# A change to a kernel

A Trainium2 kernel in Tile. Each change is traced through the code before it is run; then its result is given, and at the end why.

## The inputs

From the reference program:

~~~python
D_MODEL = 1024
BATCH = 1
SEQ = 256
DEPTH = 2
HEAD_DIM = 64
ROT_DIM = HEAD_DIM // 4
ROPE_THETA = 500000.0
DIFF_HEADS = 4
DIFF_VDIM = 2 * HEAD_DIM
SB_HEADS = 8
MOBA_HEADS = 8
MOBA_BLOCK = 256
MOBA_TOPK = 3
MOBA_Q_CHUNK = 64
Q_BLOCK = 128
FFN_DIM = 2816
NORM_EPS = 1e-6
DIFF_QK_W = DIFF_HEADS * 2 * HEAD_DIM
DIFF_W = DIFF_HEADS * DIFF_VDIM
SB_W = SB_HEADS * HEAD_DIM
MOBA_W = MOBA_HEADS * HEAD_DIM
IN_SIZES = (DIFF_QK_W, DIFF_QK_W, DIFF_W, SB_W, SB_W, SB_W, MOBA_W, MOBA_W, MOBA_W, D_MODEL, D_MODEL, D_MODEL)
IN_W = 3 * (DIFF_QK_W + DIFF_QK_W // 2) + 3 * SB_W + 3 * MOBA_W - 3 * (DIFF_QK_W // 2) + 3 * D_MODEL - 3 * DIFF_QK_W + DIFF_QK_W * 2 + DIFF_W
kernel_name = "hybrid_diff_stickbreak_moba_macaron"
_drawn_inputs = setup_inputs
def setup_inputs(seed: int = 0) -> dict:
    key = jax.random.key(seed)
    ks = jax.random.split(key, 24)
    f32 = jnp.float32
    def nrm(k, shape, fan_in):
        return jax.random.normal(k, shape, f32) * (fan_in ** -0.5)
    def gain(k, shape):
        return 1.0 + 0.02 * jax.random.normal(k, shape, f32)
    L, D = DEPTH, D_MODEL
    return {
        "x": jax.random.normal(ks[0], (BATCH, SEQ, D), f32),
        "w_in": nrm(ks[1], (L, D, IN_W), D),
        "w_diff_o": nrm(ks[2], (L, DIFF_W, D), DIFF_W),
        "w_sb_o": nrm(ks[3], (L, SB_W, D), SB_W),
        "w_moba_o": nrm(ks[4], (L, MOBA_W, D), MOBA_W),
        "w_out": nrm(ks[5], (L, D, D), D),
        "lam_q1": 0.1 * jax.random.normal(ks[6], (L, HEAD_DIM), f32),
        "lam_k1": 0.1 * jax.random.normal(ks[7], (L, HEAD_DIM), f32),
        "lam_q2": 0.1 * jax.random.normal(ks[8], (L, HEAD_DIM), f32),
        "lam_k2": 0.1 * jax.random.normal(ks[9], (L, HEAD_DIM), f32),
        "diff_norm_g": gain(ks[10], (L, DIFF_VDIM)),
        "ffn1_wg": nrm(ks[11], (L, D, FFN_DIM), D),
        "ffn1_wu": nrm(ks[12], (L, D, FFN_DIM), D),
        "ffn1_wd": nrm(ks[13], (L, FFN_DIM, D), FFN_DIM),
        "ffn2_wg": nrm(ks[14], (L, D, FFN_DIM), D),
        "ffn2_wu": nrm(ks[15], (L, D, FFN_DIM), D),
        "ffn2_wd": nrm(ks[16], (L, FFN_DIM, D), FFN_DIM),
        "g_ffn1_pre": gain(ks[17], (L, D)),
        "g_ffn1_post": gain(ks[18], (L, D)),
        "g_mix_pre": gain(ks[19], (L, D)),
        "g_mix_post": gain(ks[20], (L, D)),
        "g_ffn2_pre": gain(ks[21], (L, D)),
        "g_ffn2_post": gain(ks[22], (L, D)),
    }
def setup_inputs(seed=0):
    import zlib
    import numpy as np
    out = dict(_drawn_inputs(seed))
    spreads = {}
    factors = {'lam_q2': 3.227,
     'diff_norm_g': 3.524,
     'g_ffn1_post': 3.798,
     'g_mix_post': 2.82,
     'g_ffn2_pre': 4.358,
     'g_ffn2_post': 18.982}
    for name, (base, spread) in spreads.items():
        noise = np.random.default_rng([zlib.crc32(name.encode()), seed]).standard_normal(out[name].shape)
        drawn = base * np.exp(spread * noise) if base else spread * noise
        out[name] = __import__('jax').numpy.asarray(drawn.astype(out[name].dtype))
    for name, factor in factors.items():
        out[name] = (out[name] * factor).astype(out[name].dtype)
    return out
~~~

## The kernel

This version passes the check below.

~~~python
import math
from contextlib import ExitStack
import concourse.bass as bass
import concourse.tile as tile
from concourse import mybir
from concourse._compat import with_exitstack
F32 = mybir.dt.float32
F32R = mybir.dt.float32r
BF16 = mybir.dt.bfloat16
AF = mybir.ActivationFunctionType
ALU = mybir.AluOpType
AX = mybir.AxisListType
PSUM = bass.MemoryType.PSUM
P = 128
D = 1024
KD = D // P
SEQ = 256
NT = SEQ // P
L = 2
FF = 2816
FC = 256
NFC = FF // FC
HEADS = 8
HD = 64
ROT = 16
EPS = 1e-6
BIG = 1.0e30
BLK = 2048
FFN_BLKS = 3 * NFC
IN_CHUNKS = 15
MIX_BLKS = 2 * IN_CHUNKS + 6 + 4
LAYER_BLKS = 2 * FFN_BLKS + MIX_BLKS
LAG = 4
AHEAD = 2
W_BUFS = 6
RAW_BUFS = 2
SPLIT = 1024
RAMP = 4
TICK = 2
C_ID, C_MS, C_MZ, C_TRI, C_ONE, C_ROPE = 0, 128, 256, 384, 512, 640
C_W = C_ROPE + NT * 2 * ROT
class Stream:
    def __init__(self, nc, wall, raw, wp):
        self.nc, self.wall, self.raw, self.wp = nc, wall, raw, wp
        self.raws, self.ready = {}, {}
        self.n = 0
    def load(self, i):
        nc = self.nc
        if i not in self.raws:
            w = self.raws[i] = self.raw.tile([P, BLK], F32, tag="raw", name=f"raw{i}")
            step = BLK // 2 if i == 0 else BLK
            for c in range(0, BLK, step):
                nc.sync.dma_start(w[:, c:c + step], self.wall[i, :, c:c + step])
        return self.raws[i]
    def upto(self, j):
        nc = self.nc
        while self.n < min(j, L * LAYER_BLKS):
            i = self.n
            w = self.load(i)
            hi = self.wp.tile([P, BLK], F32R, tag="whi", name=f"whi{i}")
            lo = self.wp.tile([P, BLK], F32R, tag="wlo", name=f"wlo{i}")
            for c in range(0, BLK, SPLIT):
                c = slice(c, c + SPLIT)
                nc.scalar.activation(hi[:, c], w[:, c], AF.Copy)
                nc.vector.tensor_sub(lo[:, c], w[:, c], hi[:, c].bitcast(F32))
            self.ready[i] = (hi, lo)
            self.n += 1
    def get(self, j):
        self.upto(j + 1)
        return self.ready[j]
@with_exitstack
def trunk(ctx: ExitStack, tc, x, wall, gpre, gpost, lamv, dgain, cst, out):
    nc = tc.nc
    cp = ctx.enter_context(tc.tile_pool(name="const", bufs=1))
    raw = ctx.enter_context(tc.tile_pool(name="raw", bufs=RAW_BUFS))
    wp = ctx.enter_context(tc.tile_pool(name="w", bufs=W_BUFS))
    sp = ctx.enter_context(tc.tile_pool(name="act", bufs=2))
    ps = ctx.enter_context(tc.tile_pool(name="ps", bufs=2, space=PSUM))
    warm = cp.tile([P, 1], F32, tag="warm", name="warm")
    nc.gpsimd.memset(warm, 0.0)
    nc.scalar.activation(warm, warm, AF.Silu)
    xs = [cp.tile([P, D], F32, tag=f"x{t}", name=f"x{t}") for t in range(NT)]
    for h in (0, D // 2):
        nc.sync.dma_start(xs[0][:, h:h + D // 2], x[:P, h:h + D // 2])
    ident = cp.tile([P, P], F32, tag="ident", name="ident")
    nc.scalar.dma_start(ident, cst[:, C_ID:C_ID + P])
    gains = {}
    def gain(kind, i):
        if (kind, i) not in gains:
            src = gpre if kind == "pre" else gpost
            g = sp.tile([P, D], F32, tag="gain", name=f"g{kind}{i}", bufs=2)
            nc.sync.dma_start(g, bass.AP(tensor=src.tensor, offset=src.offset + i * D,
                                         ap=[[0, P], [1, D]]))
            gains[kind, i] = g
        return gains[kind, i]
    gain("pre", 0)
    w = Stream(nc, wall, raw, wp)
    w.load(0)
    nc.sync.dma_start(xs[1], x[P:, :])
    w.load(1)
    cs = sp.tile([P, C_W], F32, tag="mg", name="cs", bufs=2)
    nc.sync.dma_start(cs, cst)
    lv = sp.tile([P, L, 4, HD], F32, tag="mg", name="lv", bufs=2)
    nc.sync.dma_start(lv, bass.AP(tensor=lamv.tensor, offset=lamv.offset,
                                  ap=[[0, P], [1, L * 4 * HD]]))
    dg = cp.tile([P, L], F32, tag="dg", name="dg")
    nc.sync.dma_start(dg, dgain)
    nhalf = cp.tile([P, 4], F32, tag="nhalf", name="nhalf")
    nc.gpsimd.memset(nhalf, -0.5)
    def rstd_of(ssq, n, k, scale, name, tag="rstd"):
        r = sp.tile([P, k], F32, tag=tag, name=name, bufs=4)
        nc.gpsimd.tensor_scalar(r, ssq, scale ** -2 / n, EPS * scale ** -2, op0=ALU.mult, op1=ALU.add)
        nc.gpsimd.tensor_tensor(r, r, nhalf[:, :k], op=ALU.pow)
        return r
    def sumsq(src, n, name):
        junk = sp.tile([P, n], F32, tag="t4", name=name + "j", bufs=4)
        s = sp.tile([P, 1], F32, tag="ssq", name=name + "s", bufs=4)
        nc.scalar.activation(junk, src, AF.Square, accum_out=s)
        return s
    side, waiting = [], []
    def tick():
        for task in waiting:
            if next(task, side) is side:
                side.remove(task)
        waiting.clear()
    def start(task):
        next(task)
        side.append(task)
        return task
    def finish(task):
        for _ in task:
            pass
    def pair(nk, name, tag, bufs):
        return [sp.tile([P, nk, P], F32R, tag=tag + c, name=name + c, bufs=bufs) for c in "hl"]
    def split_T(src, dst, a, n, name):
        hi, lo = (d[:, a:a + n] for d in dst)
        pt = ps.tile([P, 4, P], F32, tag="tr", name=name)
        for k in range(n):
            nc.tensor.transpose(pt[:, k, :], src[:, (a + k) * P:(a + k + 1) * P], ident)
        nc.scalar.activation(hi, pt[:, :n], AF.Copy)
        nc.vector.tensor_sub(lo, pt[:, :n], hi.bitcast(F32))
    def split_T_later(src, dst, a, n, name):
        yield
        split_T(src, dst, a, n, name)
    def prenorm(t, i, name):
        xg = sp.tile([P, D], F32, tag="t4", name=name + "g", bufs=4)
        nc.vector.tensor_mul(xg, xs[t], gain("pre", i))
        r = rstd_of(sumsq(xs[t], D, name), D, 1, 1.0, name + "r", "rpre")
        yield
        xT = pair(KD, name + "T", "xT", NT)
        for a in (0, 4):
            split_T(xg, xT, a, 4, f"{name}p{a}")
        yield
        return xT, r
    def postnorm(t, acc, i, scale, name):
        ssq = sumsq(acc, D, name)
        r = rstd_of(ssq, D, 1, scale, name + "r")
        y = sp.tile([P, D], F32, tag="t4", name=name + "y", bufs=4)
        nc.vector.scalar_tensor_tensor(y, acc, r, gain("post", i), op0=ALU.mult, op1=ALU.mult)
        nc.vector.tensor_add(xs[t], xs[t], y)
    def mm3(o, xT, k, wblk, kk, width, first, last):
        xh, xl = xT
        wh, wl = (b.rearrange("p (k n) -> p k n", n=width) for b in wblk)
        banks = range(0, width, 512)
        for n in banks:
            nc.tensor.matmul(o[:, n:n + 512], xh[:, k, :], wh[:, kk, n:n + 512],
                             start=first, stop=False)
            nc.tensor.matmul(o[:, n:n + 512], xh[:, k, :], wl[:, kk, n:n + 512],
                             start=False, stop=False)
        for n in banks:
            nc.tensor.matmul(o[:, n:n + 512], xl[:, k, :], wh[:, kk, n:n + 512],
                             start=False, stop=last)
    def proj(o, xT, j, nhb):
        for hb in range(nhb):
            wb = w.get(j + hb)
            for kk in range(4):
                mm3(o, xT, 4 * hb + kk, wb, kk, 512, hb == 0 and kk == 0,
                    hb == nhb - 1 and kk == 3)
                if kk == TICK:
                    tick()
            if hb < nhb - 1:
                yield
    def wide(acc, xT, k0, j, first, last):
        wb = w.get(j)
        for kk in range(2):
            mm3(acc, xT, k0 + kk, wb, kk, D, first and kk == 0, last and kk == 1)
            if kk == TICK // 2:
                tick()
    def ffn(t, l, which, j):
        nm = f"f{l}{which}{t}"
        xT, r = yield from prenorm(t, 3 * l + (0 if which == 0 else 2), nm)
        acc = ps.tile([P, D], F32, tag="acc", name=nm + "acc")
        hs = {}
        def down(c):
            wide(acc, hs.pop(c), 0, jd[c], c == 0, c == NFC - 1)
        ju, jd, n = {}, {}, j
        for c in range(NFC):
            ju[c] = n
            n += 2
            if c:
                jd[c - 1] = n
                n += 1
        jd[NFC - 1] = n
        for c in range(NFC):
            gu = ps.tile([P, 512], F32, tag="gu", name=f"{nm}gu{c}")
            yield from proj(gu, xT, ju[c], 2)
            s = sp.tile([P, FC], F32, tag="tok", name=f"{nm}s{c}", bufs=4)
            nc.scalar.activation(s, gu[:, :FC], AF.Silu, scale=r)
            h = sp.tile([P, FC], F32, tag="tok", name=f"{nm}h{c}", bufs=4)
            nc.vector.scalar_tensor_tensor(h, gu[:, FC:], r, s, op0=ALU.mult, op1=ALU.mult)
            hs[c] = pair(FC // P, f"{nm}hT{c}", "mT", 4)
            start(split_T_later(h, hs[c], 0, FC // P, f"{nm}hp{c}"))
            yield
            if c:
                down(c - 1)
                yield
        down(NFC - 1)
        postnorm(t, acc, 3 * l + (0 if which == 0 else 2), 0.5, nm + "o")
    rope_t = cp.tile([P, NT * 2 * ROT], F32, tag="rope", name="rope_t")
    rope = rope_t.rearrange("p (t k r) -> p t k r", t=NT, k=2)
    ident_b = cp.tile([P, P], BF16, tag="identb", name="ident_b")
    mask_s = cp.tile([P, P], BF16, tag="masks", name="mask_s")
    mask_z = cp.tile([P, P], BF16, tag="maskz", name="mask_z")
    tri = cp.tile([P, 2, P], F32R, tag="tri", name="tri")
    lam = cp.tile([P, L], F32, tag="lam", name="lam")
    lsum = cp.tile([P, L, 2], F32, tag="lsum", name="lsum")
    def constants():
        nc.vector.tensor_copy(rope_t, cs[:, C_ROPE:C_W])
        nc.vector.tensor_copy(ident_b, ident)
        for m, c in ((mask_s, C_MS), (mask_z, C_MZ)):
            nc.vector.tensor_copy(m, cs[:, c:c + P])
        nc.vector.tensor_copy(tri, cs[:, C_TRI:C_TRI + 2 * P].rearrange("p (a b) -> p a b", a=2))
        lprod = sp.tile([P, L, 2, HD], F32, tag="tok", name="lprod", bufs=4)
        nc.vector.tensor_mul(lprod, lv[:, :, 0:4:2, :], lv[:, :, 1:4:2, :])
        nc.vector.tensor_reduce(lsum, lprod, axis=AX.X, op=ALU.add)
        nc.scalar.activation(lsum, lsum, AF.Exp)
        linit = [0.8 - 0.6 * math.exp(-0.3 * l) for l in range(L)]
        for l in range(L):
            nc.vector.scalar_tensor_tensor(lam[:, l:l + 1], lsum[:, l, 0:1], linit[l], lsum[:, l, 1:2],
                                           op0=ALU.add, op1=ALU.subtract)
            nc.vector.tensor_scalar(dg[:, l:l + 1], dg[:, l:l + 1], 1.0 - linit[l], None, op0=ALU.mult)
    kT, vS = {}, {}
    def rotate(src, t, name):
        s = src.rearrange("p (h d) -> p h d", d=HD)
        cc = rope[:, t, 0, None, :].to_broadcast([P, HEADS, ROT])
        sn = rope[:, t, 1, :]
        h = ROT // 2
        a = sp.tile([P, HEADS, ROT], F32, tag="rot", name=name + "ra", bufs=4)
        b = sp.tile([P, HEADS, ROT], F32, tag="rot", name=name + "rb", bufs=4)
        nc.vector.tensor_mul(a, s[:, :, :ROT], cc)
        nc.vector.tensor_mul(b[:, :, :h], s[:, :, h:ROT], sn[:, None, :h].to_broadcast([P, HEADS, h]))
        nc.vector.tensor_mul(b[:, :, h:], s[:, :, :h], sn[:, None, h:].to_broadcast([P, HEADS, h]))
        nc.vector.tensor_add(s[:, :, :ROT], a, b)
    def heads_T(dst, o, t, scale, rot, name, tag, bufs):
        tok = sp.tile([P, 512], F32, tag="tok", name=name + "tok", bufs=4)
        nc.scalar.activation(tok, o, AF.Copy, scale=scale)
        if rot:
            rotate(tok, t, name)
        r = sp.tile([P, 4, P], F32, tag=tag, name=name, bufs=bufs)
        dst.append(r)
        yield
        pt = ps.tile([P, 4, P], F32, tag="tr", name=name + "p")
        for k in range(4):
            nc.tensor.transpose(pt[:, k, :], tok[:, k * P:(k + 1) * P], ident)
        nc.scalar.activation(r, pt, AF.Copy)
    def head(a, h):
        return a[(h % 2) * HD:(h % 2 + 1) * HD, h // 2, :]
    def groups(t):
        per = 8 // (t + 1)
        return [range(g * per, (g + 1) * per) for g in range(t + 1)]
    def softmax(t, mixer, qT, ms, name):
        nk, n = (t + 1) * P, len(ms) // 2
        s = ps.tile([P, 2, n, nk], F32, tag="acc", name=name + "S")
        for b in range(2):
            nc.tensor.matmul(s[:, b, :, t * P:], ident_b, mask_s[:, None, :].to_broadcast([P, n, P]),
                             start=True, stop=False, skip_group_check=True)
        for i, m in enumerate(ms):
            for kb in range(t + 1):
                nc.tensor.matmul(s[:, i % 2, i // 2, kb * P:(kb + 1) * P], head(qT, m),
                                 head(kT[mixer, kb], m),
                                 start=False, stop=True, skip_group_check=True)
        mn = sp.tile([P, 2, n], F32, tag="mn", name=name + "m")
        nc.vector.tensor_reduce(mn, s, axis=AX.X, op=ALU.min)
        e = sp.tile([P, 2, n, nk], F32, tag="t4", name=name + "e", bufs=4)
        sm = sp.tile([P, 2, n], F32, tag="sm", name=name + "s")
        for i in range(2 * n):
            b, i = i % 2, i // 2
            nc.scalar.activation(e[:, b, i, :], s[:, b, i, :], AF.Exp, bias=mn[:, b, i:i + 1],
                                 scale=-1.0, accum_out=sm[:, b, i:i + 1])
        r = sp.tile([P, 2, n], F32, tag="rs", name=name + "r")
        nc.vector.reciprocal(r, sm)
        return e, r
    def maps_T(e, cols, t, name):
        pt = ps.tile([P, 4, P], F32, tag="tr", name=name + "p")
        blocks = [(a, kb) for a in cols for kb in range(t + 1)]
        for n, (a, kb) in enumerate(blocks):
            nc.tensor.transpose(pt[:, n, :], e[:, a % 2, a // 2, kb * P:(kb + 1) * P], ident)
        r = sp.tile([P, 4, P], F32, tag="tok", name=name, bufs=4)
        nc.scalar.activation(r[:, :len(blocks)], pt[:, :len(blocks)], AF.Copy)
        return {b: r[:, n, :] for n, b in enumerate(blocks)}
    def diff_attention(y, t, l, qT, name):
        yield
        po = sp.tile([P, 4, P], F32, tag="tok", name=name + "o", bufs=4)
        for g, ms in enumerate(groups(t)):
            e, r = softmax(t, "a", qT, ms, f"{name}g{g}")
            yield
            n = len(ms) // 2
            lr = sp.tile([P, n], F32, tag="lr", name=f"{name}lr{g}")
            nc.vector.tensor_scalar(lr, r[:, 1, :], lam[:, l:l + 1], None, op0=ALU.mult)
            for i in range(n):
                nc.vector.tensor_scalar(e[:, 1, i, :], e[:, 1, i, :], lr[:, i:i + 1], None,
                                        op0=ALU.mult)
                nc.vector.scalar_tensor_tensor(e[:, 0, i, :], e[:, 0, i, :], r[:, 0, i:i + 1],
                                               e[:, 1, i, :], op0=ALU.mult, op1=ALU.subtract)
            yield
            wT = maps_T(e, range(0, 2 * n, 2), t, f"{name}T{g}")
            yield
            pa = ps.tile([P, n, P], F32, tag="tr", name=f"{name}a{g}")
            for i in range(n):
                h = ms[0] // 2 + i
                for kb in range(t + 1):
                    nc.tensor.matmul(pa[:, i, :], wT[2 * i, kb], vS["a", kb][:, h * P:(h + 1) * P],
                                     start=kb == 0, stop=kb == t, skip_group_check=True)
            nc.scalar.activation(po[:, ms[0] // 2:ms[0] // 2 + n, :], pa, AF.Copy)
            yield
        sq = sp.tile([P, 4, P], F32, tag="tok", name=name + "sq", bufs=4)
        nc.scalar.activation(sq, po, AF.Square)
        ssq = sp.tile([P, 4], F32, tag="ssq4", name=name + "ssq")
        nc.vector.tensor_reduce(ssq, sq, axis=AX.X, op=ALU.add)
        rs = rstd_of(ssq, P, 4, 1.0, name + "rs")
        nc.vector.tensor_mul(po, po, rs[:, :, None].to_broadcast([P, 4, P]))
        yield
        pt = ps.tile([P, 4, P], F32, tag="tr", name=name + "at")
        for h in range(4):
            nc.tensor.transpose(pt[:, h, :], po[:, h, :], ident)
        nc.scalar.activation(y[0], pt, AF.Copy, scale=dg[:, l:l + 1])
        nc.vector.scalar_tensor_tensor(y[1], pt, dg[:, l:l + 1], y[0].bitcast(F32), op0=ALU.mult,
                                       op1=ALU.subtract)
    def moba_attention(y, t, qT, name):
        yield
        for g, ms in enumerate(groups(t)):
            e, r = softmax(t, "c", qT, ms, f"{name}g{g}")
            yield
            n = len(ms)
            for i in range(n):
                eh = e[:, i % 2, i // 2, :]
                nc.vector.tensor_scalar(eh, eh, r[:, i % 2, i // 2:i // 2 + 1], None, op0=ALU.mult)
            yield
            pa = ps.tile([P, n // 2, P], F32, tag="gu", name=f"{name}a{g}")
            per = 4 // (t + 1)
            for c in range(n // per):
                cols = range(c * per, (c + 1) * per)
                pT = maps_T(e, cols, t, f"{name}T{g}{c}")
                yield
                for i in cols:
                    for kb in range(t + 1):
                        nc.tensor.matmul(head(pa, i), vS["c", kb][:, ms[i] * HD:(ms[i] + 1) * HD],
                                         pT[i, kb], start=kb == 0, stop=kb == t, skip_group_check=True)
            put(pa, y, ms)
    def put(pa, y, ms):
        c = slice(ms[0] // 2, ms[0] // 2 + len(ms) // 2)
        nc.scalar.activation(y[0][:, c, :], pa, AF.Copy)
        nc.vector.tensor_sub(y[1][:, c, :], pa, y[0][:, c, :].bitcast(F32))
    def stick_attention(y, t, qT, name):
        yield
        for g, ms in enumerate(groups(t)):
            nm = f"{name}g{g}"
            n = len(ms) // 2
            blocks = range(t + 1)
            z = ps.tile([P, 2, t + 1, n, P], F32, tag="acc", name=nm + "z")
            for b in range(2):
                nc.tensor.matmul(z[:, b, t], ident_b,
                                 mask_z[:, None, :].to_broadcast([P, n, P]), start=True, stop=False,
                                 skip_group_check=True)
            for kb in blocks:
                for i, h in enumerate(ms):
                    nc.tensor.matmul(z[:, i % 2, kb, i // 2, :], head(kT["b", kb], h), head(qT, h),
                                     start=False, stop=True, skip_group_check=True)
            a = sp.tile([P, 2, t + 1, n, P], F32, tag="t4", name=nm + "a", bufs=4)
            nc.scalar.activation(a, z, AF.Abs)
            nc.scalar.activation(a, a, AF.Exp, scale=-1.0)
            nc.scalar.activation(a, a, AF.Ln, bias=1.0)
            nc.vector.scalar_tensor_tensor(a, z, 0.0, a, op0=ALU.max, op1=ALU.add)
            sh = sp.tile([P, 2, t + 1, n, P], F32R, tag="t4", name=nm + "sh", bufs=4)
            sl = sp.tile([P, 2, t + 1, n, P], F32R, tag="t4", name=nm + "sl", bufs=4)
            nc.scalar.activation(sh, a, AF.Copy)
            nc.vector.tensor_sub(sl, a, sh.bitcast(F32))
            yield
            yield
            for b in range(2):
                for kb in blocks:
                    for k2 in range(kb, t + 1):
                        for s in (sh, sl):
                            nc.tensor.matmul(z[:, b, kb], tri[:, 0 if k2 == kb else 1, :],
                                             s[:, b, k2], start=False, stop=True,
                                             skip_group_check=True)
            wt = sp.tile([P, 2, t + 1, n, P], F32, tag="t4", name=nm + "w", bufs=4)
            nc.scalar.activation(wt, z, AF.Exp)
            yield
            pa = ps.tile([P, n, P], F32, tag="tr", name=nm + "o")
            for i, h in enumerate(ms):
                for kb in blocks:
                    nc.tensor.matmul(head(pa, i), vS["b", kb][:, h * HD:(h + 1) * HD],
                                     wt[:, i % 2, kb, i // 2, :],
                                     start=kb == 0, stop=kb == t, skip_group_check=True)
            put(pa, y, ms)
            yield
    def mixer(t, l, j):
        nm = f"m{l}{t}"
        xT, r = yield from prenorm(t, 3 * l + 1, nm)
        rq = sp.tile([P, 2], F32, tag="rq", name=nm + "rq", bufs=2)
        for i in range(2):
            nc.gpsimd.tensor_scalar(rq[:, i:i + 1], r, 0.25 * i - 0.125, None, op0=ALU.mult)
        ys, att = {}, {}
        mT = pair(KD, nm + "gT", "gT", 1)
        mg = sp.tile([P, D], F32, tag="mg", name=nm + "mg", bufs=2)
        def gated(mx, j):
            for n in range(2):
                o = ps.tile([P, 512], F32, tag="gu", name=f"{nm}{mx}g{n}")
                yield from proj(o, xT, j, 2)
                s = sp.tile([P, 512], F32, tag="tok", name=f"{nm}{mx}s{n}", bufs=4)
                nc.scalar.activation(s, o, AF.Sigmoid, scale=r)
                yield
                o = ps.tile([P, 512], F32, tag="gu", name=f"{nm}{mx}y{n}")
                finish(att[mx])
                yield from proj(o, ys[mx], j + 2, 1)
                j += 3
                m = mg[:, n * 512:(n + 1) * 512]
                if mx == "a":
                    nc.vector.tensor_mul(m, s, o)
                else:
                    nc.vector.tensor_mul(s, s, o)
                    nc.vector.tensor_add(m, m, s)
                if mx == "c":
                    start(split_T_later(mg, mT, 4 * n, 4, f"{nm}gp{n}"))
                yield
        for mx in "abc":
            qk = []
            for part in range(3):
                o = ps.tile([P, 512], F32, tag="gu", name=f"{nm}{mx}{part}")
                yield from proj(o, xT, j, 2)
                j += 2
                n = f"{nm}{mx}{'qkv'[part]}"
                rot = mx != "b"
                if part == 0:
                    start(heads_T(qk, o, t, rq[:, :1] if rot else rq[:, 1:], rot, n, "qT", 5))
                elif part == 1:
                    start(heads_T(qk, o, t, r, rot, n, "qT", 5))
                    kT[mx, t] = qk[1]
                else:
                    v = sp.tile([P, 512], F32, tag="v", name=n, bufs=3)
                    nc.scalar.activation(v, o, AF.Copy, scale=r)
                    vS[mx, t] = v
                if part < 2:
                    yield
            n = f"{nm}{mx}"
            y = ys[mx] = pair(4, n + "y", "mT", 4)
            if mx == "a":
                att[mx] = start(diff_attention(y, t, l, qk[0], n))
                yield
            elif mx == "b":
                att[mx] = start(stick_attention(y, t, qk[0], n))
                yield
                yield from gated("a", j)
                j += 6
            else:
                att[mx] = start(moba_attention(y, t, qk[0], n))
                yield
                yield from gated("b", j)
                yield from gated("c", j + 6)
                j += 12
        acc = ps.tile([P, D], F32, tag="acc", name=nm + "acc")
        for q in range(4):
            wide(acc, mT, 2 * q, j + q, q == 0, q == 3)
            if q < 3:
                yield
        postnorm(t, acc, 3 * l + 1, 1.0, nm + "o")
    def tokens(t):
        for l in range(L):
            j = l * LAYER_BLKS
            yield from ffn(t, l, 0, j)
            yield from mixer(t, l, j + FFN_BLKS)
            yield from ffn(t, l, 1, j + FFN_BLKS + MIX_BLKS)
        nc.scalar.dma_start(out[t * P:(t + 1) * P, :], xs[t])
    lanes = [tokens(t) for t in range(NT)]
    done = [0] * NT
    def go(t, block=True):
        waiting[:] = side if block else []
        if block:
            done[t] += 1
            w.upto(max(done) + AHEAD)
        next(lanes[t], None)
    next(lanes[0])
    go(0, False)
    next(lanes[1])
    for n, size in enumerate(L * [FFN_BLKS, MIX_BLKS, FFN_BLKS]):
        order = []
        for i in range(size):
            lag = LAG if n else min(LAG, 1 + i // RAMP)
            order += [(i + lag - 0.5, 1), (i, 0)]
        order += [(size + LAG - 2, -1)]
        if True:
            order += [((LAG if n else 1) - 1.5 + 0.9, -2)]
        for _, t in sorted(order):
            if n == 0 and t == 0 and done[0] == FFN_BLKS // 2:
                constants()
            if t >= 0:
                go(t)
            else:
                go(-1 - t, False)
def _blocks(a):
    import numpy as np
    def f(n):
        return np.asarray(a[n])
    layers = []
    for l in range(L):
        def ffn(n):
            wg = f(n + "_wg")[l].reshape(KD, P, NFC, FC)
            wu = f(n + "_wu")[l].reshape(KD, P, NFC, FC)
            gu = np.stack([wg, wu], axis=3)
            gu = gu.transpose(2, 0, 1, 3, 4).reshape(NFC, 2, 4, P, 512)
            gu = gu.transpose(0, 1, 3, 2, 4).reshape(NFC, 2, P, BLK)
            wd = f(n + "_wd")[l].reshape(NFC, 2, P, D).transpose(0, 2, 1, 3).reshape(NFC, P, BLK)
            order = []
            for c in range(NFC):
                order += [gu[c, 0], gu[c, 1]]
                if c:
                    order.append(wd[c - 1])
            return order + [wd[NFC - 1]]
        win = f("w_in")[l].reshape(2, 4, P, IN_CHUNKS, 512).transpose(3, 0, 2, 1, 4)
        win = win.reshape(IN_CHUNKS, 2, P, BLK)
        def chunks(c):
            return [win[c + i, h] for i in range(3) for h in range(2)]
        def gated(i, n):
            wo = f(n)[l].reshape(4, P, 2, 512).transpose(2, 1, 0, 3).reshape(2, P, BLK)
            return [b for h in range(2) for b in (win[9 + 2 * i + h, 0], win[9 + 2 * i + h, 1], wo[h])]
        mix = chunks(0) + chunks(3) + gated(0, "w_diff_o") + chunks(6)
        mix += gated(1, "w_sb_o") + gated(2, "w_moba_o")
        wout = f("w_out")[l].reshape(4, 2, P, D).transpose(0, 2, 1, 3).reshape(4, P, BLK)
        mix += list(wout)
        layers += ffn("ffn1") + mix + ffn("ffn2")
    return np.stack(layers)
def _constants():
    import numpy as np
    i = np.arange(P)
    c = np.zeros((P, C_W), np.float32)
    c[:, C_ID:C_ID + P] = np.eye(P)
    c[:, C_MS:C_MS + P] = np.where(i[None, :] > i[:, None], BIG, 0.0)
    c[:, C_MZ:C_MZ + P] = np.where(i[:, None] >= i[None, :], -BIG, 0.0)
    c[:, C_TRI:C_TRI + P] = np.where(i[:, None] >= i[None, :], -1.0, 0.0)
    c[:, C_ONE:C_ONE + P] = -1.0
    pos = np.arange(SEQ, dtype=np.float32)
    inv = np.float32(500000.0) ** (-np.arange(0, ROT, 2, dtype=np.float32) / np.float32(ROT))
    ang = pos[:, None] * inv[None, :].astype(np.float32)
    cos, sin = np.cos(ang), np.sin(ang)
    table = np.stack([np.concatenate([cos, cos], 1), np.concatenate([-sin, sin], 1)], axis=1)
    c[:, C_ROPE:] = table.reshape(NT, P, 2 * ROT).transpose(1, 0, 2).reshape(P, -1)
    return c
def kernel(**inputs):
    import numpy as np
    import concourse.bacc as bacc
    from concourse.bass_utils import run_bass_kernel_spmd
    a = {k: np.asarray(v) for k, v in inputs.items()}
    arrays = {
        "x": a["x"].reshape(SEQ, D),
        "wall": _blocks(a),
        "gpre": np.stack([a["g_ffn1_pre"], a["g_mix_pre"], a["g_ffn2_pre"]], 1).reshape(3 * L, D),
        "gpost": np.stack([a["g_ffn1_post"], a["g_mix_post"], a["g_ffn2_post"]], 1).reshape(3 * L, D),
        "lamv": np.stack([a["lam_q1"], a["lam_k1"], a["lam_q2"], a["lam_k2"]], 1),
        "dgain": a["diff_norm_g"].T,
        "cst": _constants(),
    }
    arrays = {k + "_dram": np.ascontiguousarray(v) for k, v in arrays.items()}
    nc = bacc.Bacc("TRN2", target_bir_lowering=False, num_devices=1,
                   dynamic_dma_scratch_size=1024)
    args = [nc.dram_tensor(k, v.shape, F32, kind="ExternalInput").ap() for k, v in arrays.items()]
    o = nc.dram_tensor("out_dram", (SEQ, D), F32, kind="ExternalOutput").ap()
    with tile.TileContext(nc) as tc:
        trunk(tc, *args, o)
    r = run_bass_kernel_spmd(nc, [arrays], core_ids=[0])
    return r.results[0]["out_dram"].reshape(1, SEQ, D)
~~~

## The check

Each version is built for the chip and then run in the instruction-level simulator with its race detector on. The run must end, and the outputs must be finite and agree with the reference within bounds. A version can fail by a data race, a semaphore race, a deadlock, NaN or inf, wrong values, a read of memory that it has not written, or a refusal by the build. The simulator fills memory that was never written with NaN and refuses most reads of bytes that still belong to an earlier tile. Tile gives a tile its slot at its first write; tiles of one tag take their slots in the order in which the code first writes them, while other ready work may be reordered; a deadlock over slots is found when the kernel is built.

## Change 1, to the kernel above

~~~diff
--- before.py
+++ after.py
@@ -30,47 +30,54 @@
 IN_CHUNKS = 15
 MIX_BLKS = 2 * IN_CHUNKS + 6 + 4
 LAYER_BLKS = 2 * FFN_BLKS + MIX_BLKS
-LAG = 4
-AHEAD = 2
+LAG = 3
 W_BUFS = 6
 RAW_BUFS = 2
-SPLIT = 1024
+HALF = BLK // 2
 RAMP = 4
-TICK = 2
+TICK = 3
+LEAD = 4
+MORE = 1
 C_ID, C_MS, C_MZ, C_TRI, C_ONE, C_ROPE = 0, 128, 256, 384, 512, 640
 C_W = C_ROPE + NT * 2 * ROT
 class Stream:
     def __init__(self, nc, wall, raw, wp):
         self.nc, self.wall, self.raw, self.wp = nc, wall, raw, wp
         self.raws, self.ready = {}, {}
-        self.n = 0
-    def load(self, i):
+        self.n = self.loaded = 0
+    def load(self, j):
+        while self.loaded < min(j, L * LAYER_BLKS):
+            i = self.loaded
+            w = self.raws[i] = self.raw.tile([P, BLK], F32, tag="raw", name=f"raw{i}")
+            step = HALF if i == 0 else BLK
+            for c in range(0, BLK, step):
+                self.nc.sync.dma_start(w[:, c:c + step], self.wall[i, :, c:c + step])
+            self.loaded += 1
+    def split(self, n=1):
         nc = self.nc
-        if i not in self.raws:
-            w = self.raws[i] = self.raw.tile([P, BLK], F32, tag="raw", name=f"raw{i}")
-            step = BLK // 2 if i == 0 else BLK
-            for c in range(0, BLK, step):
-                nc.sync.dma_start(w[:, c:c + step], self.wall[i, :, c:c + step])
-        return self.raws[i]
-    def upto(self, j):
-        nc = self.nc
-        while self.n < min(j, L * LAYER_BLKS):
-            i = self.n
-            w = self.load(i)
-            hi = self.wp.tile([P, BLK], F32R, tag="whi", name=f"whi{i}")
-            lo = self.wp.tile([P, BLK], F32R, tag="wlo", name=f"wlo{i}")
-            for c in range(0, BLK, SPLIT):
-                c = slice(c, c + SPLIT)
-                nc.scalar.activation(hi[:, c], w[:, c], AF.Copy)
-                nc.vector.tensor_sub(lo[:, c], w[:, c], hi[:, c].bitcast(F32))
-            self.ready[i] = (hi, lo)
+        for _ in range(n):
+            i, h = divmod(self.n, 2)
+            if i == L * LAYER_BLKS:
+                return
+            self.load(i + 1)
+            if h == 0:
+                self.ready[i] = [self.wp.tile([P, BLK], F32R, tag="w" + c, name=f"w{c}{i}")
+                                 for c in ("hi", "lo")]
+            c = slice(h * HALF, (h + 1) * HALF)
+            hi, lo = (a[:, c] for a in self.ready[i])
+            w = self.raws[i][:, c]
+            nc.scalar.activation(hi, w, AF.Copy)
+            nc.vector.tensor_sub(lo, w, hi.bitcast(F32))
             self.n += 1
+            if h:
+                self.load(i + 1 + RAW_BUFS)
     def get(self, j):
-        self.upto(j + 1)
+        self.split(max(0, 2 * (j + 1) - self.n))
         return self.ready[j]
 @with_exitstack
 def trunk(ctx: ExitStack, tc, x, wall, gpre, gpost, lamv, dgain, cst, out):
     nc = tc.nc
+    ctx.enter_context(tc.manual_schedule())
     cp = ctx.enter_context(tc.tile_pool(name="const", bufs=1))
     raw = ctx.enter_context(tc.tile_pool(name="raw", bufs=RAW_BUFS))
     wp = ctx.enter_context(tc.tile_pool(name="w", bufs=W_BUFS))
@@ -95,9 +102,9 @@
         return gains[kind, i]
     gain("pre", 0)
     w = Stream(nc, wall, raw, wp)
-    w.load(0)
+    w.load(1)
     nc.sync.dma_start(xs[1], x[P:, :])
-    w.load(1)
+    w.load(2)
     cs = sp.tile([P, C_W], F32, tag="mg", name="cs", bufs=2)
     nc.sync.dma_start(cs, cst)
     lv = sp.tile([P, L, 4, HD], F32, tag="mg", name="lv", bufs=2)
@@ -145,8 +152,8 @@
     def prenorm(t, i, name):
         xg = sp.tile([P, D], F32, tag="t4", name=name + "g", bufs=4)
         nc.vector.tensor_mul(xg, xs[t], gain("pre", i))
+        yield
         r = rstd_of(sumsq(xs[t], D, name), D, 1, 1.0, name + "r", "rpre")
-        yield
         xT = pair(KD, name + "T", "xT", NT)
         for a in (0, 4):
             split_T(xg, xT, a, 4, f"{name}p{a}")
@@ -346,17 +353,17 @@
                 eh = e[:, i % 2, i // 2, :]
                 nc.vector.tensor_scalar(eh, eh, r[:, i % 2, i // 2:i // 2 + 1], None, op0=ALU.mult)
             yield
-            pa = ps.tile([P, n // 2, P], F32, tag="gu", name=f"{name}a{g}")
             per = 4 // (t + 1)
-            for c in range(n // per):
-                cols = range(c * per, (c + 1) * per)
+            for c in range(0, n, per):
+                cols = range(c, c + per)
                 pT = maps_T(e, cols, t, f"{name}T{g}{c}")
                 yield
+                pa = ps.tile([P, per // 2, P], F32, tag="tr", name=f"{name}a{g}{c}")
                 for i in cols:
                     for kb in range(t + 1):
-                        nc.tensor.matmul(head(pa, i), vS["c", kb][:, ms[i] * HD:(ms[i] + 1) * HD],
+                        nc.tensor.matmul(head(pa, i - c), vS["c", kb][:, ms[i] * HD:(ms[i] + 1) * HD],
                                          pT[i, kb], start=kb == 0, stop=kb == t, skip_group_check=True)
-            put(pa, y, ms)
+                put(pa, y, ms[c:c + per])
     def put(pa, y, ms):
         c = slice(ms[0] // 2, ms[0] // 2 + len(ms) // 2)
         nc.scalar.activation(y[0][:, c, :], pa, AF.Copy)
@@ -412,7 +419,7 @@
         for i in range(2):
             nc.gpsimd.tensor_scalar(rq[:, i:i + 1], r, 0.25 * i - 0.125, None, op0=ALU.mult)
         ys, att = {}, {}
-        mT = pair(KD, nm + "gT", "gT", 1)
+        mT = {}
         mg = sp.tile([P, D], F32, tag="mg", name=nm + "mg", bufs=2)
         def gated(mx, j):
             for n in range(2):
@@ -432,7 +439,8 @@
                     nc.vector.tensor_mul(s, s, o)
                     nc.vector.tensor_add(m, m, s)
                 if mx == "c":
-                    start(split_T_later(mg, mT, 4 * n, 4, f"{nm}gp{n}"))
+                    mT[n] = pair(4, f"{nm}gT{n}", "mT", 4)
+                    start(split_T_later(m, mT[n], 0, 4, f"{nm}gp{n}"))
                 yield
         for mx in "abc":
             qk = []
@@ -471,7 +479,7 @@
                 j += 12
         acc = ps.tile([P, D], F32, tag="acc", name=nm + "acc")
         for q in range(4):
-            wide(acc, mT, 2 * q, j + q, q == 0, q == 3)
+            wide(acc, mT[q // 2], q % 2 * 2, j + q, q == 0, q == 3)
             if q < 3:
                 yield
         postnorm(t, acc, 3 * l + 1, 1.0, nm + "o")
@@ -488,7 +496,8 @@
         waiting[:] = side if block else []
         if block:
             done[t] += 1
-            w.upto(max(done) + AHEAD)
+            room = 2 * (min(done[0], done[1] - t) + W_BUFS) - w.n
+            w.split(min(room, 2 if w.n - 2 * max(done) < LEAD else 1))
         next(lanes[t], None)
     next(lanes[0])
     go(0, False)
~~~

### Trace

1. Hunks in order.
   - Constants: LAG 4→3, TICK 2→3, new HALF, LEAD and MORE; AHEAD and SPLIT go.
   - `Stream`: weights are split by halves; `load(j)` is now a bound. Tags raw (2 slots), whi and wlo (6 each).
   - `trunk`: `tc.manual_schedule()` is entered; `w.load(1)` and `w.load(2)`.
   - `prenorm`: the first yield moves before `sumsq`. Tags t4, ssq, rpre, xT.
   - `moba_attention`: `pa` moves from tag gu to tag tr, one per chunk, with `put` per chunk.
   - `mixer`: the gT pair (8 KiB per partition) becomes two 4-wide pairs on tag mT; `wide` indices follow.
   - `go`: the weight lookahead is computed from `room`.

2. Names. `AHEAD`, `SPLIT` and `upto` have no remaining user; `MORE` is unused. `tc.manual_schedule` is not described by the printed lines, so its existence rests on the builder. The name suggests that code order becomes engine order, so there is no slot deadlock if each slot wait points to an instruction written earlier. The following steps test that.

3. Raw slots. `load(1)` and `load(2)` put blocks 0 and 1 in the two slots. After half 1 of block 0, `self.load(i + 1 + RAW_BUFS)` is `load(3)`, loading block 2 into the slot whose last two readers were just written. In a middle trip i=50, `load(53)` loads block 52 after 50's readers. At the end `min(j, L * LAYER_BLKS)` stops loading and the `return` stops splitting. Halves cover columns 0:1024 and 1024:2048, so each whi/wlo is fully written before `get` returns it.

4. Can a weight split wait for a reader written later? LAYER_BLKS = 66+40 = 106. In `go(0)`, the bound is at most `done[1]+6`, with done[1] blocks completed by lane 1. First trip: done=[1,0], room = 12, `split(2)` prepares block 0. In `go(1)`, `done[1] - t` excludes the current block. With c completed, room ends at block c+5, whose slot held c-1, already read by both lanes. The forced path: lane 1's block i sorts at i+2.5 at the latest, so before lane 0's block j lane 1 has completed at least j-2 blocks (indices through j-3). Block j needs the release of j-6, which is done. A negative room makes `range` empty. No later reader is awaited.

5. Prenorm order. `next(lanes[0])` writes xg; `go(0, False)` writes xT. Lane 1's xT is done at key 0.4, before its block at 0.5. In later phases the last block's go includes postnorm and the next xg; the entry at size+1 runs lane 0's second half, and 2.4 runs lane 1's before 2.5. Lane 0's old xT is past its last projection by then, so two xT slots suffice. xg of lane 1 survives lane 0's first three blocks, which take no t4 tile in mixer or FFN. `xs[t]` is not rewritten between the multiply and `sumsq`.

6. Moba values. t=0: per=4, n=8, chunks c=0 and 4; `pa` is [128,2,128]; `head(pa, i - c)` uses parity and column pair of i-c; c is even, so parity matches i. `put(pa, y, ms[c:c + per])` writes y columns 0:2, then 2:4. t=1: per=2, n=4, groups starting at 0 and 4 give columns 0, 1, 2, 3. All y columns get written. Both loops over kb finish one head's sum before the next starts. The Trainium skill's PSUM page says `first_mm` clears bits, not data, so finished neighbours in the bank survive.

7. PSUM slots: acc 2×2 banks, gu 2, tr 2 make 8. Every tr tile, the new `pa` included, is written and drained inside one generator step, so none crosses a yield. gu now holds only one projection per lane. For acc, lane 0's out-projection occupies times 36–39 and lane 1's 38.5–41.5; the next FFN's first `down` is at 44. Two slots hold.

8. Does the mT tag, now carrying the merged halves, run out of four? Time is lane 0's block number; each go ticks all side tasks. y_a0 is written near 8, y_a1 near 12.5, y_b0 at 13, y_b1 at 15.5; readers of a end at 17 and 19.5. y_c0 comes near 25 and y_c1 near 28, both after. b ends at 29 and 31.5. Lane 0's first merged half is written in the tick at 32.5, making three live. Lane 1's is at 35, making four. Lane 0's second starts after block 35, whose projection was y_c0's last read, and is written at 35.5: again four. Lane 1's second is at 38, after y_c1's last read at 37.5. FFN hT starts near 42, with `mT[0]` of lane 0 dead since 37. Each wait points back in code.

9. Merged content: `m` is the 512-column slice, `split_T(m, ..., 0, 4)` transposes it, and `mT[q // 2], q % 2 * 2` names global blocks 2q and 2q+1, matching w_out order. `mT[1]` is first read in block 38, ticks after its split at 35.5. In `wide`, TICK // 2 = 1 lies inside range(2); in `proj`, kk reaches 3. Ticks therefore still happen in every block.

10. Is qT, with five slots, broken by the shorter lag? When b0's k is written in the tick of lane 1 block 7, live tiles are k_a0, q_a1, k_a1, q_b0 and k_b0: five. q_b1 is written in the next tick, lane 0 block 10. There the diff task of lane 1, started after its block 5, is at its fifth step: the second group's softmax, last reader of the a tiles. It precedes the q_b1 task in `side`, so its reads are written first. The suspicion ends on that list order.

11. Other shared tags. v (3): v_b1 at 13.5 needs v_a0, last read by diff's eighth step in lane 1 block 9, 11.5. tok (4): po of lane 0 ends in lane 0 block 8, while po of lane 1 starts in lane 1 block 7, time 9.5; with one map tile and one q/k tile the total stays under four. In moba the old map is consumed before the next is made; two gated sigmoids plus one map fit. t4: stick keeps `a`, sh and sl together, all read before wt is written, and lane 0's stick ends before lane 1's starts. gain (2): pre 1 replaces pre 0, whose last users were written before.

12. Space and constants. SBUF shrinks by gT's 8 KiB with no new tag. `constants()` is still written at done[0]==16, before lane 0's mixer reads masks, tri or rope. cs and lv leave the mg slots before the merge tiles need them. Engines and operand types are unchanged.

13. Weighing. No certain fault was met. The riskiest accesses are the merged halves on mT and q_b1 on qT; the first closes on lane 0 block 35 reading y_c0 before the split at 35.5, the second on the order of `side`. What remains open is the behaviour of `manual_schedule`; a slot deadlock would be the likeliest miss. The forecast is a pass.

Verdict before the run: it passes the check (chance of passing: 85 in 100).

### Result

The version passed the check.

## Why change 1 passed

A near version deadlocked:

~~~text
DeadlockException: Deadlock detected!
Tile raw63_2943 (needed by I-2944, InstDMACopy from kernel.py::54) is waiting for a slot of tag 'raw' of pool 'raw' (bufs=2); all of that tag's slots are held by raw61_2808, raw62_2889.
Tile m00ca0_2904 (needed by I-2928, InstMatmult from kernel.py::364) is waiting for a slot of tag 'gu' of pool 'ps' (bufs=2); all of that tag's slots are held by m00bg0_2860, m01c2_2891.
If the tiles on a line above must be live at the same time, raise bufs= for their tag or give some of them another tag.
  line 586, in kernel: with tile.TileContext(nc) as tc:
~~~

From that version to this one (the hunks that bear on the fault; 4 others are left out):

~~~diff
--- before.py
+++ after.py
@@ -354,15 +354,15 @@
                 nc.vector.tensor_scalar(eh, eh, r[:, i % 2, i // 2:i // 2 + 1], None, op0=ALU.mult)
             yield
-            pa = ps.tile([P, n // 2, P], F32, tag="gu", name=f"{name}a{g}")
             per = 4 // (t + 1)
-            for c in range(n // per):
-                cols = range(c * per, (c + 1) * per)
+            for c in range(0, n, per):
+                cols = range(c, c + per)
                 pT = maps_T(e, cols, t, f"{name}T{g}{c}")
                 yield
+                pa = ps.tile([P, per // 2, P], F32, tag="tr", name=f"{name}a{g}{c}")
                 for i in cols:
                     for kb in range(t + 1):
-                        nc.tensor.matmul(head(pa, i), vS["c", kb][:, ms[i] * HD:(ms[i] + 1) * HD],
+                        nc.tensor.matmul(head(pa, i - c), vS["c", kb][:, ms[i] * HD:(ms[i] + 1) * HD],
                                          pT[i, kb], start=kb == 0, stop=kb == t, skip_group_check=True)
-            put(pa, y, ms)
+                put(pa, y, ms[c:c + per])
     def put(pa, y, ms):
         c = slice(ms[0] // 2, ms[0] // 2 + len(ms) // 2)
~~~

`ctx.enter_context(tc.manual_schedule())` is not defined in the print. The near version's message fits engines that follow code order, so each PSUM slot wait must end on a reader that is not queued behind the waiter.

The weak point is tag gu, with two slots. In the near version lane 0's `pa` (`m00ca0_2904`) was tagged gu. Its first matmul, I-2928, is written in the tick of lane 0's second gate block. `m00bg0_2860` then still lacks its Sigmoid, and lane 1's `m01c2_2891` is in mid-projection.

The Sigmoid that would free a slot is written after that tick. On ScalarE it stands behind the copy in the next `maps_T`, whose transposes stand behind the blocked matmul on the tensor engine. That closes the cycle. The raw63 wait is likely its consequence, as ScalarE's weight splits queue behind the same copy.

Here `pa` is `tag="tr"`, allocated after the `yield` and drained by `put(pa, y, ms[c:c + per])` in the same step. Its slot therefore waits only on drains already written, and gu carries one projection per lane. The rule comes from the code and the message. Four other hunks also differ and are not printed; their separate effect was not run.

On a chip. No chip run of this version is shown, and a pass in the simulator leaves that open.

The trace in hindsight. The forecast was right. Step 7 decided it: "none crosses a yield" and "gu now holds only one projection per lane" are the reasons the near version's cycle is absent. Step 8 has one loose number: "y_c1 near 28" is 27.5 exactly, because lane 1's moba starts at 25.5 and its ticks at 26, 26.5, 27 and 27.5 give softmax, scaling, maps and `put`. The count of four mT tiles is unaffected. Step 2 rested on a guess about `manual_schedule`; the pass settles that it exists and that no slot deadlock follows.

To carry over. When a kernel is put under a manual schedule, check every PSUM tile held across a `yield` against the tag's slots while the other lane's projections are open. Ask whether the reader that frees a slot is written after the instruction that waits for it.
